# A change to a kernel

A Trainium2 kernel in Tile. Each change is traced through the code before it is run; then its result is given, and at the end why.

## The inputs

From the reference program:

~~~python
D_MODEL = 1024
BATCH = 1
SEQ = 512
DEPTH = 1
DEC_BATCH = 8
DEC_SEQ = 8
PAST_LEN = 4096
PAGE_SIZE = 128
SSM_INNER = D_MODEL
SSM_HEAD_DIM = 64
SSM_HEADS = SSM_INNER // SSM_HEAD_DIM
SSM_GROUPS = 2
SSM_STATE = 128
SSM_CONV = 4
SSM_CHUNK = 64
SSM_CONV_DIM = SSM_INNER + 2 * SSM_GROUPS * SSM_STATE
ML_HEADS = 4
ML_V_DIM = D_MODEL // ML_HEADS
ML_QK_DIM = ML_V_DIM // 2
ML_INNER = ML_HEADS * ML_V_DIM
ML_QK_WIDTH = ML_HEADS * ML_QK_DIM
ML_CHUNK = 64
MIX_WIDTH = SSM_INNER + ML_INNER
IN_WIDTH = SSM_INNER + SSM_CONV_DIM + SSM_HEADS + 2 * ML_QK_WIDTH + ML_INNER + 2 * ML_HEADS + ML_INNER
N_MEM = 256
X_HEADS = 4
X_HEAD_DIM = D_MODEL // X_HEADS
X_WIDTH = X_HEADS * X_HEAD_DIM
FFN_HIDDEN = ((8 * D_MODEL + 3 * 256 - 1) // (3 * 256)) * 256
EPS = 1e-6
kernel_name = 'hymba_ssd_mlstm_memxattn_step'
~~~

## The kernel

This version passes the check below. Parts that the changes do not touch are left out, as marked.

~~~python
from contextlib import ExitStack
import ml_dtypes
import numpy as np
import concourse.bacc as bacc
import concourse.bass as bass
import concourse.tile as tile
from concourse import mybir
from concourse.bass_utils import run_bass_kernel_spmd
F32 = mybir.dt.float32
F32R = mybir.dt.float32r
BF16 = mybir.dt.bfloat16
AF = mybir.ActivationFunctionType
ALU = mybir.AluOpType
AX = mybir.AxisListType
PSUM = bass.MemoryType.PSUM
P = 128
T = 576
TP = 512
TS = 64
NB = 8
KT = 8
# ... lines 22 to 24 left out
HALVES = [(0, 256), (256, 320)]
HCHUNKS = [CHUNKS[:2], CHUNKS[2:]]
EHALVES = [(0, 288), (288, 288)]
ECHUNKS = [[(0, 128), (128, 128), (160, 128)], [(288, 128), (416, 128), (448, 128)]]
NFFN = 22
CB = 603
CS = 515
# ... lines 32 to 88 left out
CUT = 512
# ... lines 90 to 94 left out
def build(nc, tc, ctx, I, O):
    V, A, G, S, TE = nc.vector, nc.scalar, nc.gpsimd, nc.sync, nc.tensor
    mm = TE.matmul
    cp = ctx.enter_context(tc.tile_pool(name="const", bufs=1))
    wp = ctx.enter_context(tc.tile_pool(name="weights", bufs=1))
# ... lines 100 to 106 left out
    def SL(slot, name, dt=F32, shape=(P, KT, T)):
        return big.tile(list(shape), dt, name=name, tag="s%d" % slot, bufs=1)
    def GP(name="g"):
        return pg.tile([P, 512], F32, name=name, tag="g")
    def MP(name="m"):
# ... lines 112 to 131 left out
    loads = []
    def split_w(src, n=1024, cut=CUT, acc=False, pool=None, to=None, raw=None):
        if raw is None:
            raw = wp.tile([P, 1024], F32, name="raw", tag="raw", bufs=2)
        loads.append(S.dma_start(raw[:, :n], src))
        if to:
            split(*to, raw[:, :n])
            return to
        hi, lo = [(pool or wp).tile([P, 1024], F32R, name=k, tag=k, bufs=NWX if pool else 3) for k in ("whi", "wlo")]
        A.copy(hi[:, :n], raw[:, :n])
        for e, a, b in ((V, 0, cut), (G, cut, n)):
            if b > a and e is G and acc:
                A.activation(lo[:, a:b], hi[:, a:b].bitcast(F32), AF.Copy, scale=-1.0)
                G.dma_start(lo[:, a:b], src[:, a:b], accum_op=ALU.add)
            elif b > a:
                e.tensor_tensor(lo[:, a:b], raw[:, a:b], hi[:, a:b].bitcast(F32), op=ALU.subtract)
        return hi, lo
    def split(hi, lo, src, eng=None):
        A.copy(hi, src)
        (eng or V).tensor_tensor(lo, src, hi.bitcast(F32), op=ALU.subtract)
    def gemm(ps, units, xh, xl, t0, n, k0=0, k1=None, order=None):
# ... lines 153 to 160 left out
    def gemm2(units, xh, xl, evac, name, halves=(0, 1), alloc=None, order=None, parts=HALVES):
        for i in halves:
            t0, n = parts[i]
            ps = (alloc or GP)(name)[:, :n]
            m = gemm(ps, units, xh, xl, t0, n, order=order)
            evac(t0, n, ps)
        return m
    def act(t):
        return lambda k, t0, n: t[:, k, t0:t0 + n]
# ... lines 170 to 172 left out
        ps = (alloc or BP)("ps_ss")
# ... lines 174 to 186 left out
        V.tensor_tensor(a, y, y, op=ALU.mult)
        V.scalar_tensor_tensor(a, a, -0.5, v, op0=ALU.mult, op1=ALU.mult)
        rops.append(V.scalar_tensor_tensor(r, a, 1.5, y, op0=ALU.add, op1=ALU.mult))
        return r
    def rstd_rows(rc, chunks, out, alloc=None):
        for c0 in range(0, len(chunks), 3):
# ... lines 193 to 212 left out
    def load_mem(hl, raw):
        for k in range(KT):
            A.activation(hl[:, 0, k, :], raw[:, k, :], AF.Copy, scale=PAR("g_mem", k))
            V.scalar_tensor_tensor(hl[:, 1, k, :], raw[:, k, :], PAR("g_mem", k), hl[:, 0, k, :].bitcast(F32),
                                   op0=ALU.mult, op1=ALU.subtract)
    stv = ExitStack()
    ml = stv.enter_context(tc.tile_pool(name="ml", bufs=1, reuse_waits="tile"))
    CT = ml.tile([P, 5, 104], F32, name="CT")
    cumst = ml.tile([80, T], BF16, name="cumst")
    sxst = ml.tile([68, T], BF16, name="sxst")
    mrow = ml.tile([4, TS], F32, name="mrow")
    ncum = ml.tile([P, 4, 16], F32, name="ncum")
    wend = ml.tile([P, 5, 16], F32, name="wend")
    decp = ml.tile([P, 4, 16], F32, name="decp")
    wendm = ml.tile([P, 5, 4], F32, name="wendm")
    scalem = ml.tile([P, 4, 4], F32, name="scalem")
    expnm = ml.tile([P, 4, 4], F32, name="expnm")
    xraw = SL(2, "xraw")
    uh = SL(3, "uh", F32R, (P, KT, 640))
    ul = SL(4, "ul", F32R)
    xs = SL(5, "xs")
    U, UL = act(uh), act(ul)
    rxb = ml.tile([P, T], F32, name="rxb")
    wz = ml.tile([P, 256], BF16, name="wz")
    V.memset(wz, 0.0)
    psw = MP("ps_warm")
    for _ in range(NWARM):
        mm(psw[:, 0:256], wz[:, 0:128], wz, start=True, stop=True, skip_group_check=True)
    S.dma_start(par, I["par"])
    wi = [[wp.tile([P, 1024], F32R, name=k, tag=k, bufs=3) for k in ("whi", "wlo")] for _ in range(2)]
    raws = [wp.tile([P, 1024], F32, name="raw", tag="raw", bufs=2) for _ in range(2)]
    for k in range(KT):
        if k % 2 == 0:
            c = slice(128 * k, 128 * k + 256)
            S.dma_start(raws[0][:, c], I["win"][1][:, c])
        S.dma_start(xraw[:, k, :], I["xT"][:, k, :])
        if k % 2 == 0:
            S.dma_start(raws[1][:, c], I["win"][2][:, c])
            split(wi[0][0][:, c], wi[0][1][:, c], raws[0][:, c])
        uhk = A.activation(uh[:, k, 0:T], xraw[:, k, :], AF.Copy, scale=PAR("g_pre", k))
        ulk = V.scalar_tensor_tensor(ul[:, k, :], xraw[:, k, :], PAR("g_pre", k), uh[:, k, 0:T].bitcast(F32),
                                     op0=ALU.mult, op1=ALU.subtract)
        if k % 2 == 0:
            split(wi[1][0][:, c], wi[1][1][:, c], raws[1][:, c])
    S.dma_start(c32, I["c32"])
    S.dma_start(c16, I["c16"])
    ps0 = [[GP("ps_in")[:, :n] for _, n in HALVES], [GP("ps_in")[:, :256], MP("ps_in")[:, :320]]]
# ... lines 260 to 267 left out
    with tc.issue_after(uhk.ins), tc.issue_after(ulk.ins):
        w2 = split_w(I["win"][3], cut=1024)
    st = ExitStack()
    sp = st.enter_context(tc.tile_pool(name="startp", bufs=1, reuse_waits="tile"))
    ssqx = sp.tile([P, 640], F32, name="ssqx")
    G.memset(ssqx[:, T:640], 1.0)
    with tc.high_priority(offset=300), tc.issue_after(uhk.ins), tc.issue_after(ulk.ins):
        for k in range(KT):
            last = add_sq(sp, ssqx, xraw[:, k, :], k)
    ps0.append([MP("ps_in")[:, :n] for _, n in HALVES])
    gemm(ps0[2][0], [(*w2, KT)], U, UL, 0, 256)
    stop = gemm(ps0[2][1], [(*w2, KT)], U, UL, 256, 320, 0, NSS)
    with tc.issue_after(stop.ins), tc.high_priority(offset=300):
        rx = rstd_cols([ssqx], CHUNKS, "rx")
    with tc.issue_after(ssq_mm[-1].ins):
        gemm(ps0[2][1], [(*w2, KT)], U, UL, 256, 320, NSS, KT)
    with tc.issue_after(last[0].ins):
# ... lines 285 to 287 left out
    with tc.issue_after(last[0].ins), tc.issue_after(last[1].ins):
        w3 = split_w(I["win"][4], cut=1024)
    ps0.append([BP("ps_in")[:, :256], None])
    stop = gemm(ps0[3][0], [(*w3, KT)], U, UL, 0, 256)
    with tc.issue_after(stop.ins), tc.high_priority(offset=300):
        rstd_rows(rx, CHUNKS, rxb)
    st.close()
    def in_tile(i, evac, cut=CUT):
        if i < 5:
            for (t0, n), ps in zip(HALVES, ps0[i - 1]):
                if ps is None:
                    ps = GP("ps_in")[:, :n]
                    with tc.issue_after(rows[-1].ins):
                        gemm(ps, [(*w3, KT)], U, UL, t0, n)
                evac(t0, n, xs[:, 5 + i, t0:t0 + n] if i < 3 else ps)
        else:
            with tc.issue_after(pows[0].ins), tc.issue_after(rops[0].ins):
# ... lines 305 to 311 stand in the diff
    bc = bcp.tile([P, 4, T], F32, name="bc")
    cdup = bcp.tile([16, 2, TS], F32, name="cdup")
    stgp = ExitStack()
    gp_ = stgp.enter_context(tc.tile_pool(name="gates", bufs=1, reuse_waits="tile"))
    xg = gp_.tile([68, T], F32, name="xg", tag="xg")
    gb = cp.tile([P, 1], F32, name="gb")
    mcol = cp.tile([P, 1], F32, name="mcol")
# ... lines 319 to 321 left out
    def gate_tile():
        with tc.issue_after(rops[0].ins):
            hi, lo = split_w(I["win"][0], cut=1024)
        h3, l3 = [w.rearrange("p (k c) -> p k c", c=P) for w in (hi, lo)]
        V.tensor_copy(h3[:, :, 64:104], l3[:, :, 0:40])
        for t0, n in HALVES:
            ps = GP("ps_in")[:, :n]
            for k in range(KT):
                mm(ps[0:104, :], h3[:, k, 0:104], U(k, t0, n), start=k == 0, stop=k == KT - 1, skip_group_check=True)
                mm(ps[0:40, :], h3[:, k, 0:40], UL(k, t0, n), start=False, stop=k == KT - 1, skip_group_check=True)
# ... lines 332 to 335 left out
            A.activation(xc, xc, AF.Identity, bias=gb[0:40, :], scale=C32("sgn")[0:40, :])
    st = ExitStack()
    cv = st.enter_context(tc.tile_pool(name="conv", bufs=1, reuse_waits="tile"))
    convo = cv.tile([P, 12, 27], F32, name="convo")
    cst = cv.tile([P, 12, NB, 3], F32, name="cst")
    S.dma_start(cst, I["convst"])
    def conv_tile(j, dst):
        cb = cv.tile([P, 604], F32, name="cb", tag="cb", bufs=2)
        G.memset(cb[:, 0:3], 0.0)
        sm = cb[:, CS:CB].rearrange("p (b t) -> p b t", t=11)
        G.tensor_copy(sm[:, :, 0:3], cst[:, j, :, :])
        def ev(t0, n, ps):
            V.tensor_tensor(cb[:, 3 + t0:259 + t0], ps[:, 0:256], rxb[:, t0:t0 + 256], op=ALU.mult)
            if t0:
                V.tensor_tensor(sm[:, :, 3:11], ps[:, 256:320].rearrange("p (b t) -> p b t", t=8),
# ... lines 351 to 353 left out
        G.tensor_copy(convo[:, j, 3:27].rearrange("p (b t) -> p b t", t=3), sm[:, :, 8:11])
        e = V
        ac = cv.tile([P, 604], F32, name="ac", tag="ac", bufs=2)
        A.activation(ac[:, 0:600], cb[:, 0:600], AF.Identity, scale=PAR("convw", 4 * j), bias=PAR("convb", j))
# ... lines 358 to 363 left out
    qk = SL(1, "qk")
    def qk_tile(j):
        in_tile(13 + j, lambda t0, n, ps: V.scalar_tensor_tensor(
            qk[:, j, t0:t0 + n], ps, float(P ** -0.5) if j < 4 else 1.0, rxb[:, t0:t0 + n], op0=ALU.mult, op1=ALU.mult))
# ... lines 368 to 374 left out
    S.dma_start(O["convo"], convo)
    st.close()
# ... lines 377 to 379 left out
    S.dma_start(rmask, I["rmask"])
    ig = row("ig")
    S.dma_start(ig[32:36, :], xg[36:40, :])
# ... lines 383 to 385 left out
    A.activation(e1, e1, AF.Exp, scale=-1.0)
    pl = row("pl", 36)
    V.tensor_scalar(pl, e1, L1P[9], None, op0=ALU.mult)
    for k in range(8, -1, -1):
        V.scalar_tensor_tensor(pl, pl, L1P[k], e1, op0=ALU.add, op1=ALU.mult)
    V.scalar_tensor_tensor(pl, x36, 0.0, pl, op0=ALU.max, op1=ALU.add)
# ... lines 392 to 394 left out
    V.tensor_tensor_scan(cum, rmask, la, 0.0, op0=ALU.mult, op1=ALU.add)
    r4 = slice(32, 36)
    r1 = row("r1", 100)
    with tc.issue_after(pows[0].ins):
        G.memset(r1, 0.0)
# ... lines 400 to 402 left out
    l2, gpr = row("l2", tag="e1"), row("gpr", tag="rmask")
# ... lines 404 to 419 left out
    r2 = row("r2", 4, tag="i2")
# ... lines 421 to 432 left out
        V.tensor_tensor(d1, src, bt, op=ALU.subtract)
        V.tensor_copy(bt, d1)
        A.copy(st_[32:32 + n, :], bt)
        V.tensor_tensor(d1, d1, bt, op=ALU.subtract)
# ... lines 437 to 468 left out
    st = ExitStack()
    sd = st.enter_context(tc.tile_pool(name="ssd", bufs=1, reuse_waits="tile"))
    maskp4 = C16("maskp").unsqueeze(1).to_broadcast([P, 4, P])
    def ssd_prompt(g):
        Bt, Ct = bc[:, g, :], bc[:, 2 + g, :]
        ps = MP("ps_bt")
# ... lines 475 to 478 left out
        ps = MP("ps_cb")
        for c in range(4):
            mm(ps[:, c * P:(c + 1) * P], Bt[:, c * P:(c + 1) * P], Ct[:, c * P:(c + 1) * P], start=True, stop=True,
               skip_group_check=True)
# ... lines 483 to 553 left out
    sd = st2.enter_context(tc.tile_pool(name="ssds", bufs=1, side="right", reuse_waits="tile"))
# ... lines 555 to 559 left out
        ps = BP("ps_xts")
# ... lines 561 to 564 left out
    ps = BP("ps_bts")
# ... lines 566 to 579 left out
    for g in range(2):
# ... lines 581 to 588 left out
        G.tensor_tensor(lm, lm, masks8, op=ALU.add)
# ... lines 590 to 593 left out
        for h in range(8):
            k, j = h % 2, (8 * g + h) // 2
            mm(psi[64 * k:64 * k + 64, j * TS:(j + 1) * TS], xdts[:, 8 * g + h, :], lm[:, h, :], start=True, stop=True,
               skip_group_check=True)
# ... lines 598 to 600 left out
    ps = BP("ps_eg")
# ... lines 602 to 630 left out
    ps = BP("ps_yt")
# ... lines 632 to 639 left out
    zp = stv.enter_context(tc.tile_pool(name="zp", bufs=1, reuse_waits="tile"))
# ... lines 641 to 649 left out
        for c0 in range(0, len(chunks), 2):
# ... lines 651 to 681 left out
    st = ExitStack()
    mp_ = st.enter_context(tc.tile_pool(name="mlp", bufs=1, reuse_waits="tile"))
# ... lines 684 to 691 left out
        V.tensor_tensor(d, d, ex, op=ALU.max)
# ... lines 693 to 696 left out
        V.tensor_tensor(v, d, d, op=ALU.mult)
        V.tensor_tensor(v, v, ss, op=ALU.mult)
        V.tensor_scalar(v, v, 1.0 / 256.0, EPS, op0=ALU.mult, op1=ALU.add)
        G.tensor_tensor(yy, v, C32("nhalf")[:, :n4], op=ALU.pow)
        V.tensor_tensor(a, yy, yy, op=ALU.mult)
        V.scalar_tensor_tensor(a, a, -0.5, v, op0=ALU.mult, op1=ALU.mult)
        V.scalar_tensor_tensor(a, a, 1.5, yy, op0=ALU.add, op1=ALU.mult)
        V.tensor_tensor(a, a, d, op=ALU.mult)
        return a
    for h in range(4):
# ... lines 707 to 718 left out
        for c in range(4):
            mm(pss[:, c * P:(c + 1) * P], k[:, c * P:(c + 1) * P], q[:, c * P:(c + 1) * P], start=True, stop=True,
               skip_group_check=True)
        V.tensor_tensor(dm, dm, pss, op=ALU.mult)
# ... lines 723 to 748 left out
        for dv in range(2):
# ... lines 750 to 752 left out
            A.copy(qk[:, 4 * dv + h, 0:TP], pst)
    st2 = ExitStack()
    ms = st2.enter_context(tc.tile_pool(name="mls", bufs=1, side="right", reuse_waits="tile"))
    psb = BP("ps_ds")
    pb3 = psb[:, 0:256].rearrange("p (h t) -> p h t", h=4)
    for h in range(4):
        mm(psb[:, h * TS:(h + 1) * TS], sel[:68, h:h + 1].to_broadcast([68, P]), sxst[:, TP:T], start=h == 0, stop=h == 3,
           skip_group_check=True)
    es = ms.tile([P, 4, TS], F32, name="es")
    A.activation(es, pb3, AF.Exp)
    masks4 = C16("masks")[:TS, :].unsqueeze(1).to_broadcast([TS, 4, TS])
    ds_ = ms.tile([TS, 4, TS], F32, name="ds_")
    V.tensor_tensor(ds_, pb3[:TS], CT[:TS, 4, 64:68].unsqueeze(2).to_broadcast([TS, 4, TS]), op=ALU.add)
    G.tensor_tensor(ds_, ds_, masks4, op=ALU.add)
    A.activation(ds_, ds_, AF.Exp)
    pss = BP("ps_ss")
    for h in range(4):
        mm(pss[:TS, h * TS:(h + 1) * TS], qk[:, 4 + h, TP:T], qk[:, h, TP:T], start=True, stop=True, skip_group_check=True)
# ... lines 771 to 773 left out
    for b in range(NB):
        G.tensor_tensor(qpad[:, :, b, (b % 4) * 8:(b % 4) * 8 + 8], qk[:, 0:4, TP + 8 * b:TP + 8 * b + 8],
                        es[:, :, 8 * b:8 * b + 8], op=ALU.mult)
    psk = BP("ps_ks")
    for h in range(4):
        TE.transpose(psk[:TS, h * P:(h + 1) * P], qk[:, 4 + h, TP:T], ident)
    kws = ms.tile([TS, 4, P], F32, name="kws")
    V.tensor_tensor(kws, psk[:TS, :].rearrange("p (h k) -> p h k", h=4),
                    wendm[:TS, 4, :].unsqueeze(2).to_broadcast([TS, 4, P]), op=ALU.mult)
    for hb in range(2):
        r = slice(32 * hb, 32 * hb + 32)
        kst, vst = stacks(ms, kws.rearrange("p h k -> p (h k)"), vts.rearrange("p h k -> p (h k)"), hb)
        psn = BP("ps_nh")
        for h in range(4):
            mm(psn[32 * h:32 * h + 32, 0:257], ds_[r, h, r], vt[4][r, h, 0:257], start=True, stop=False,
               tile_position=(32 * hb, 32 * h), skip_group_check=True)
        for b in range(4):
            bb = 4 * hb + b
            c0 = ms.tile([P, 4, 258], F32, name="c0", tag="t4", bufs=3)
            S.dma_start(c0, I["c0"][bb])
            for h in range(4):
                mm(psn[32 * h:32 * h + 32, 0:257], qpad[:, h, bb, :], c0[:, h, 0:257], start=False, stop=b == 3,
                   skip_group_check=True)
            km = ms.tile([96, 512], F32R, name="km", tag="km", bufs=1)
            A.activation(km, kst.bitcast(F32), AF.Copy, scale=C32("bmask")[:96, b:b + 1])
            cn = c0
            for h in range(4):
                ps = BP("ps_cu")
                mm(ps[:, 0:258], km[:, h * P:(h + 1) * P], vst[:, h * 258:(h + 1) * 258], start=True, stop=True)
                V.scalar_tensor_tensor(cn[:, h, :], c0[:, h, :], es[:, h, 8 * bb + 7:8 * bb + 8], ps[:, 0:258],
                                       op0=ALU.mult, op1=ALU.add)
            S.dma_start(O["cs"][bb], cn)
# ... lines 806 to 808 left out
        V.tensor_tensor(m4, C32("m4")[:4, :].rearrange("p (h t) -> p h t", h=4),
                        mrow[:, r].unsqueeze(1).to_broadcast([4, 4, 32]), op=ALU.mult)
# ... lines 811 to 813 left out
        A.activation(ex, psx[:, 0:1], AF.Exp, scale=-1.0)
# ... lines 815 to 820 left out
        A.copy(qk[:, :, TP + 32 * hb:TP + 32 * hb + 32], pst[:, 0:256].rearrange("p (d t) -> p d t", d=8))
    st2.close()
    st.close()
    def tmp():
        return ml.tile([P, 512], F32, name="tmp", tag="tmp", bufs=2)
    def z_evac(j):
        def ev(t0, n, ps):
            t = tmp()[:, 0:n]
            V.tensor_tensor(ps, ps, rxb[:, t0:t0 + n], op=ALU.mult)
            A.activation(t, ps, AF.Tanh, scale=0.5)
# ... lines 831 to 833 left out
            add_sq(None, ssqg[j // 4], yj, j % 4, n, t0=t0, q=t)
        return ev
    ssqg = [zp.tile([P, 640], F32, name="ssqg%d" % g) for g in range(2)]
    for g in range(2):
        G.memset(ssqg[g][:, T:640], 1.0)
    for j in range(8):
        in_tile(21 + j, z_evac(j))
# ... lines 841 to 846 stand in the diff
    def gn_stats(g):
        gn_rc[g] = ssqg[g], rstd_cols([ssqg[g]], CHUNKS, "rg%d" % g, 512.0, GP)
    def gn_apply(g):
        rb, rc = gn_rc[g]
        rb = rb[:, 0:T]
# ... lines 852 to 858 stand in the diff
    def og_evac(j):
        def ev(t0, n, ps):
            t = tmp()[:, 0:n]
            V.tensor_tensor(t, ps, rxb[:, t0:t0 + n], op=ALU.mult)
            A.activation(t, t, AF.Tanh, scale=0.5)
            hm = qk[:, 4 * (j % 2) + j // 2, t0:t0 + 256]
            V.scalar_tensor_tensor(hm, t[:, 0:256], 1.0, hm, op0=ALU.add, op1=ALU.mult)
            if t0:
                G.tensor_copy(ogs[:, j, :], t[:, 256:320])
        return ev
    GN = {0: lambda: gn_stats(0), 1: lambda: gn_stats(1), 2: lambda: gn_apply(0), 4: lambda: gn_apply(1)}
    for j in range(8):
# ... lines 871 to 886 stand in the diff
    pn.append(ctx.enter_context(tc.tile_pool(name="pn", bufs=1, space=PSUM, reuse_waits="tile")))
    def ssq_tile(name):
        ssq = ph.tile([P, 640], F32, name=name, tag="ssq", bufs=2)
        G.memset(ssq[:, T:640], 1.0)
        return ssq
    def post_rstd(i, ssq, rb, name):
        return rstd_rows(rstd_cols([ssq], HCHUNKS[i], name, alloc=B0), HCHUNKS[i], rb, B0)
    def post_add(i, f, x, rb, js=range(8), pool=True):
        t0, n = HALVES[i]
        c = slice(t0, t0 + n)
# ... lines 897 to 900 left out
    def pre_parts(i, x, h_, l_, gain, js=range(8)):
        t0, n = HALVES[i]
        c = slice(t0, t0 + n)
        for j in js:
            A.activation(h_[:, j, c], x[:, j, c], AF.Copy, scale=PAR(gain, j))
            V.scalar_tensor_tensor(l_[:, j, c], x[:, j, c], PAR(gain, j), h_[:, j, c].bitcast(F32),
                                   op0=ALU.mult, op1=ALU.subtract)
    def pre_sums(i, x, ssq, js=range(8)):
        t0, n = HALVES[i]
# ... lines 910 to 919 left out
    def weights(key, src, n=1024, pool=None, cut=CUT, acc=False):
# ... lines 921 to 925 left out
        kept.append((key, split_w(src, n, cut, acc, pool)))
# ... lines 927 to 929 left out
    f = SL(5, "f_mix")
    st = ExitStack()
    at = st.enter_context(tc.tile_pool(name="attn", bufs=1, reuse_waits="tile"))
# ... lines 933 to 935 left out
    evs, ahead = [], []
    def presplit(n):
        while ahead:
            n_, c, t_ = ahead.pop(0)
            h_ = at.tile([P, 1024], F32R, name="preh", tag="prh", bufs=1)
            with tc.issue_after(evs[-1].ins):
                A.copy(h_[:, c], t_[:, c])
            V.tensor_tensor(t_[:, c], t_[:, c], h_[:, c].bitcast(F32), op=ALU.subtract)
            G.dma_start(pre[:, n_, c], t_[:, c])
        for _ in range(n):
            n_ = turns.pop(0)
            k, j = PRE[n_]
            c = slice(512 if j == 5 else 0, 1024)
            t_ = at.tile([P, 1024], F32, name="prel", tag=("pr", "prl", "mv")[n_ % 3], bufs=1)
            G.dma_start(t_[:, c], I[{"xo": "wxo", "g": "wgate", "u": "wup"}[k]][j][:, c])
# ... lines 951 to 967 stand in the diff
            V.scalar_tensor_tensor(memh[:, 1, k, :], memraw[:, k, :], PAR("g_mem", k), memh[:, 0, k, :].bitcast(F32),
                                   op0=ALU.mult, op1=ALU.subtract)
            add_sq(ph, ssqm, memraw[:, k, :], k, 256)
    rmem = {}
    def memory_norm():
        rmem[0] = rstd_cols([ssqm], CHUNKS[:2], "rmem", alloc=B1)
        rstd_rows(rmem[0], CHUNKS[:2], rmem_b, B1)
    def o2_evac(j):
        def ev(t0, n, ps):
            fj = f[:, j, t0:t0 + n]
            V.tensor_tensor(fj, fj, ps, op=ALU.add)
            add_sq(ph, ssq, fj, j, n, t0=t0)
            evs.append(A.activation(fj, fj, AF.Copy, scale=PAR("g_pmix", j)))
# ... lines 981 to 1008 stand in the diff
    with tc.issue_after(m.ins):
        rc = rstd_cols([ssq], HCHUNKS[1], "po1", alloc=B0)
# ... lines 1011 to 1027 stand in the diff
            V.tensor_tensor(mo[:, kk, :], ps, rmem_b, op=ALU.mult)
            split(mk[:, 0, kk, :], mk[:, 1, kk, :], mo[:, kk, :], None if ws else G)
        S.dma_start(O["mk"][:, 2 * h:2 * h + 2, :], mo)
# ... lines 1031 to 1037 stand in the diff
            split(mv[:, 0], mv[:, 1], mo)
            S.dma_start(O["mv"][:, :, h * 256:(h + 1) * 256], mo)
        m = gemm_tok(I["wmv"][h], mem_act(0), mem_act(1), CHUNKS[:2], ev, units=ws)
# ... lines 1041 to 1047 stand in the diff
        def ev(t0, n, ps):
            c = slice(t0, t0 + 256)
            A.copy(qh[:, j, c], ps[:, 0:256])
            V.tensor_tensor(ql[:, j, c], ps[:, 0:256], qh[:, j, c].bitcast(F32), op=ALU.subtract)
            if t0:
# ... lines 1053 to 1067 stand in the diff
                t = 2 * tp + t2
                o = pss[:, t2 * 256:(t2 + 1) * 256]
                for kk in range(2):
                    j = 2 * h + kk
                    a_, b_ = qh[:, j, t * P:(t + 1) * P], ql[:, j, t * P:(t + 1) * P]
                    mm(o, a_, mk[:, 0, kk, :], start=kk == 0, stop=False, skip_group_check=True)
                    mm(o, b_, mk[:, 0, kk, :], start=False, stop=False, skip_group_check=True)
                    mm(o, a_, mk[:, 1, kk, :], start=False, stop=kk == 1, skip_group_check=True)
            V.reduce_max(mx[:, 2 * tp:2 * tp + 2], pss.rearrange("p (a m) -> p a m", a=2), axis=AX.X)
            V.tensor_tensor(mx[:, 2 * tp:2 * tp + 2], mx[:, 2 * tp:2 * tp + 2], nscol[:, 2 * tp:2 * tp + 2], op=ALU.mult)
            for t2 in range(2):
                t = 2 * tp + t2
                A.activation(pr[:, t, :], pss[:, t2 * 256:(t2 + 1) * 256], AF.Exp, scale=scol[:, t:t + 1],
                             bias=mx[:, t:t + 1], accum_out=sm[:, t:t + 1])
            c2 = slice(2 * tp, 2 * tp + 2)
            V.reciprocal(sm[:, c2], sm[:, c2])
            (V if tp else G).tensor_tensor(pr[:, c2], pr[:, c2], sm[:, c2].unsqueeze(2).to_broadcast([P, 2, 256]),
                                           op=ALU.mult)
        return pr
    def attn_values(h, pr, mv):
        prh = at.tile([P, 2, 512], F32R, name="prh", tag="prh", bufs=1)
        prl = at.tile([P, 2, 512], F32R, name="prl", tag="prl", bufs=1)
        for m in range(2):
            pst = MP("ps_pt")
            for t in range(4):
                TE.transpose(pst[:, t * P:(t + 1) * P], pr[:, t, m * P:(m + 1) * P], ident)
            split(prh[:, m, :], prl[:, m, :], pst)
        for dv in range(2):
            j = 2 * h + dv
            pso = MP("ps_ov")
            cc = slice(dv * P, (dv + 1) * P)
# ... lines 1099 to 1102 left out
            split(oh[:, j, 0:TP], ol[:, j, 0:TP], pso)
    kv = [s5[:, 1024 * i:1024 * i + 1024] for i in range(3)]
    turn = [0]
    def cached(src):
        t_ = kv[turn[0] % len(kv)].rearrange("p (h m) -> p h m", h=4)
        turn[0] += 1
        S.dma_start(t_, src)
        return t_
    def pick(dst, hb, src, lhs, name):
        for pair in range(2):
            ps = (B0, B1)[pair](name)
            for b2 in range(2):
                b = 2 * pair + b2
                o = ps[:, 256 * b2:256 * b2 + 256]
                for d in range(2):
                    t_ = cached(src[4 * hb + b, :, d])
                    for h in range(4):
                        mm(o[32 * h:32 * h + 32, :], lhs(h, d), t_[:, h, :], start=d == 0, stop=d == 1,
                           skip_group_check=True)
            for b2 in range(2):
                b = 2 * pair + b2
                o = ps[:, 256 * b2:256 * b2 + 256]
                if b == 0:
                    V.tensor_scalar(dst, o, C32("bmask")[:, 0:1], None, op0=ALU.mult)
                else:
                    V.scalar_tensor_tensor(dst, o, C32("bmask")[:, b:b + 1], dst, op0=ALU.mult, op1=ALU.add)
# ... lines 1129 to 1136 stand in the diff
        V.reciprocal(sm, sm)
        V.tensor_scalar(pr, pr, sm, None, op0=ALU.mult)
        pst = (B0, B1)[hb]("ps_pts")
        for m in range(2):
            TE.transpose(pst[:, m * P:(m + 1) * P], pr[:, m * P:(m + 1) * P], ident)
        A.copy(pt, pst[:, 0:256])
    def attn_samples_v(hb):
        pt, ot = s5[:, 3584 + 256 * hb:3840 + 256 * hb], s5[:, 4096 + 256 * hb:4352 + 256 * hb]
        tt = slice(TP + 32 * hb, TP + 32 * hb + 32)
        pick(ot, hb, I["vc"], lambda h, m: pt[:, m * P + 32 * h:m * P + 32 * h + 32], "ps_os")
# ... lines 1147 to 1153 left out
        V.tensor_tensor(ol4, p4, oh4.bitcast(F32), op=ALU.subtract)
    mk, m = mem_key(3, wm[:2])
    with tc.issue_after(m.ins):
        rc = rstd_cols([ssq], HCHUNKS[0], "po0", alloc=B0)
    mv, m = mem_value(3, wm[2:])
    with tc.issue_after(m.ins):
# ... lines 1160 to 1169 left out
    with tc.issue_after(m.ins):
        rc2[1] = rstd_cols([ssq2], HCHUNKS[1], "p21", alloc=B1)
    m = xq(5, 1)
    with tc.issue_after(m.ins):
        rstd_rows(rc2[1], HCHUNKS[1], rb2, B1)
    m = xq(6, 1)
    with tc.issue_after(m.ins):
        rc2[0] = rstd_cols([ssq2], HCHUNKS[0], "p20", alloc=B1)
    m = xq(7, 1)
    with tc.issue_after(m.ins):
# ... lines 1180 to 1182 left out
    V.tensor_tensor(qsm, qsm, rb2[:, TP:T].unsqueeze(1).to_broadcast([P, 8, TS]), op=ALU.mult)
    last = None
    for h in range(3, -1, -1):
        xq(2 * h + 1, 0)
        xq(2 * h, 0)
        if last:
            mk = mem_key(h)
            attn_values(*last)
        pr = attn_scores(h, mk)
# ... lines 1192 to 1199 left out
    st.close()
    bx = ctx.enter_context(tc.tile_pool(name="bx", bufs=1, reuse_waits="tile"))
    wxs = ExitStack()
    wx = wxs.enter_context(tc.tile_pool(name="wx", bufs=1, reuse_waits="tile"))
    f = SL(4, "f_xo")
    ssq = ssq_tile("ssqxo")
    def xo(j, i, pool=None):
        t0, n = EHALVES[i]
        ps, w = GP("ps_xo")[:, :n], weights(("xo", j), I["wxo"][j], pool=pool, cut=1024)
        def step(k0, k1):
# ... lines 1210 to 1213 left out
            return m, A.activation(f[:, j, t0:t0 + n], ps, AF.Copy, scale=PAR("g_postx", j))
        return step
    u3h = SL(3, "u3h", F32R)
    u3l = SL(5, "u3l", F32R)
# ... lines 1218 to 1222 left out
    E = [slice(t0, t0 + n) for t0, n in EHALVES]
# ... lines 1224 to 1230 left out
        W[key] = wp.tile([P, 1024], F32, name="raw", tag="raw", bufs=2)
        S.dma_start(W[key], src)
    def cast(key, low, pool=None):
        hi, lo = [(pool or wp).tile([P, 1024], F32R, name=k, tag=k, bufs=NWX if pool else 3) for k in ("whi", "wlo")]
# ... lines 1235 to 1243 left out
    def product(key, bank, i, k, xh, xl, order=None):
        t0, n = EHALVES[i]
# ... lines 1246 to 1250 left out
        ps = alloc("ps_ss")
        for c, (t0, _) in enumerate(ECHUNKS[i]):
# ... lines 1253 to 1260 left out
        V.tensor_tensor(a, y, y, op=ALU.mult)
        V.scalar_tensor_tensor(a, a, -0.5, v, op0=ALU.mult, op1=ALU.mult)
        V.scalar_tensor_tensor(r, a, 1.5, y, op0=ALU.add, op1=ALU.mult)
        R[name] = r
    def root_rows(name, i, alloc):
        ps = alloc("ps_rb")
        for c, (t0, n) in enumerate(ECHUNKS[i]):
# ... lines 1268 to 1280 left out
        V.tensor_tensor(c, c, o, op=ALU.add)
# ... lines 1282 to 1304 left out
        ps = B[("xo", j), 1]
# ... lines 1306 to 1313 left out
    for n_, j in enumerate(XO1):
# ... lines 1315 to 1358 left out
    for n_, (key, p) in enumerate(order):
# ... lines 1360 to 1368 left out
        V.tensor_tensor(out, a, b, op=ALU.subtract)
    blocks = {}
    def parts(n_):
        k = 5 if n_ < 3 else 1
        if k not in blocks:
            blocks[k] = bx.tile([P, 16, 288], F32R, name="b5", tag="b5") if k == 5 else SL(1, "b1", F32R, (P, 16, 288))
        return [blocks[k][:, 4 * m:4 * m + 4, :] for m in ((2, 3), (0, 1), (0, 1), (2, 3))[n_ - 1]]
# ... lines 1376 to 1379 left out
        V.tensor_tensor(lo, src, hi.bitcast(F32), op=ALU.subtract)
# ... lines 1381 to 1383 left out
    for n_, p, q, src in ((3, 17.95, 18.8, B12), (4, 18.85, 19.25, B21), (1, 21.05, 21.45, B11), (2, 21.5, 22.3, B22)):
# ... lines 1385 to 1391 left out
    class Pair:
        def __init__(s, j, up, hh, hl):
            s.j, s.up, s.hh, s.hl = j, up, hh, hl
            s.src = I["wup" if up else "wgate"]
            s.r1 = wp.tile([P, 1024], F32, name="raw", tag="raw", bufs=2)
            S.dma_start(s.r1, s.src[j])
        def load(s):
            s.r2 = fp.tile([P, 1024], F32, name="rawx", tag="rawx", bufs=2)
            S.dma_start(s.r2, s.src[s.j + 1])
            s.l1 = fp.tile([P, 1024], F32R, name="wacc", tag="wacc", bufs=2)
            s.low(s.l1, s.r1, s.j)
        def low(s, out, raw, j, c=slice(0, 1024)):
# ... lines 1404 to 1408 left out
        def high1(s):
            s.h1 = wp.tile([P, 1024], F32R, name="whi", tag="whi", bufs=3)
# ... lines 1411 to 1414 left out
        def parts2(s):
            s.h2, s.l2 = [wp.tile([P, 1024], F32R, name=k, tag=k, bufs=3) for k in ("whi", "wlo")]
# ... lines 1417 to 1420 left out
        def place3(s):
            s.h3, s.l3 = [wp.tile([P, 1024], F32R, name=k, tag=k, bufs=3) for k in ("whi", "wlo")]
# ... lines 1423 to 1429 left out
        def factor(s, w):
            if w == 6:
                return s.h4, K3(s.l3[:, LB])
            t_ = [getattr(s, k + "123"[w // 2]) for k in "hl"]
# ... lines 1434 to 1438 left out
        def bank(s):
            return (MP if s.up else GP)("ps_u" if s.up else "ps_g")[:, :288]
        def mul(s, ps, w, b, start=True):
            fh, fl = s.factor(w)
            for k in range(4):
                wh, wl = fh[:, k, :], fl[:, k, :]
                mm(ps, wh, b[0][:, k, :], start=start and k == 0, stop=False, skip_group_check=True)
                mm(ps, wh, b[1][:, k, :], start=False, stop=False, skip_group_check=True)
                m = mm(ps, wl, b[0][:, k, :], start=False, stop=k == 3, skip_group_check=True)
            return m
        def done(s, a, i, ps, more=None):
# ... lines 1450 to 1455 left out
            if more is not None:
                t_ = ct[:, 1, :]
# ... lines 1458 to 1462 left out
        def early(s):
            s.x, y = s.bank(), s.bank()
            s.mul(s.x, 0, b11)
            c = cc[:, 0:288]
            A.copy(c, s.x)
            s.mul(y, 1, b21)
            s.done(0, 0, y, c)
        def mid(s):
            s.mul(s.x, 2, parts(2), False)
            s.c2, c3 = ct[:, 0, :], cc[:, 288:576]
            s.ev2 = A.copy(s.c2, s.x)
            s.z = s.bank()
            s.mul(s.z, 3, parts(1))
            s.mul(s.x, 4, parts(3), False)
            s.ev3 = A.copy(c3, s.x)
            s.done(1, 1, s.z, c3)
        def late(s):
            s.mul(s.x, 5, parts(4), False)
            s.done(1, 0, s.x)
            s.mul(s.z, 6, b22, False)
            s.done(0, 1, s.z, s.c2)
# ... lines 1484 to 1498 left out
        t0, n = HALVES[i]
        return gemm(ps, [(*w, nk)], act(hh), act(hl), t0, n, k0, k1)
    def down_chunk(c, nk, order, last, w_of, evac):
        ps, n1 = {}, nk - 2
# ... lines 1503 to 1506 left out
        for n_, (j, i) in enumerate(order[:3]):
# ... lines 1508 to 1510 left out
        for n_, (j, i) in enumerate(order):
# ... lines 1512 to 1515 left out
        t0, n = HALVES[i]
        A.copy(f2[:, j, t0:t0 + n], ps)
    def ev_add(n_, j, i, ps, m):
        t0, n = HALVES[i]
        V.tensor_tensor(f2[:, j, t0:t0 + n], f2[:, j, t0:t0 + n], ps, op=ALU.add)
    pp = []
    for n_ in range(2):
        at_(14.0 + n_ / 10, lambda n_: pp.append(Pair(4, n_, *H)), n_)
    for p, n_, step in ((19.05, 0, "load"), (19.1, 1, "load"), (21.9, 0, "sums"), (22.05, 0, "high1"), (22.6, 0, "diffs"),
                        (23.0, 0, "place3"), (23.05, 0, "parts2"), (23.9, 1, "sums"), (24.1, 0, "parts3"),
                        (24.45, 0, "parts4"), (24.48, 0, "early"), (24.97, 1, "high1"), (25.0, 0, "mid"),
                        (25.4, 1, "diffs"), (26.05, 1, "parts2"), (26.48, 1, "early"), (27.5, 0, "late"),
                        (28.05, 1, "place3"), (28.1, 1, "parts3"), (28.45, 1, "parts4"), (28.5, 1, "mid")):
        at_(p, lambda n_, step: getattr(pp[n_], step)(), n_, step)
    plan.sort()
    with tc.manual_schedule(engines={TE.engine, A.engine, V.engine, G.engine, S.engine}):
# ... lines 1532 to 1535 left out
        fp = ctx.enter_context(tc.tile_pool(name="ffn", bufs=1, reuse_waits="tile"))
        gt = fp.tile([P, 8, 288], F32, name="gt")
        sw = fp.tile([P, 1024], F32, name="sw")
# ... lines 1539 to 1558 left out
    def w_of(j):
        if j not in kept:
            src = I["wdown"][j, :, 2048:2816]
            raw = fp.tile([P, 1024], F32, name="rawx", tag="rawx", bufs=2) if j % 2 else None
# ... lines 1563 to 1565 left out
        t0, n = HALVES[i]
        fj = f2[:, j, t0:t0 + n]
        V.tensor_tensor(fj, fj, ps, op=ALU.add)
        e = add_sq(ph, ssqf, fj, n_, n, t0=t0)
        A.activation(fj, fj, AF.Copy, scale=PAR("g_postffn", j))
# ... lines 1571 to 1577 left out
        n, ps = len(chunks), B0("ps_ss")
        for c, (t0, _) in enumerate(chunks):
# ... lines 1580 to 1588 left out
        V.tensor_tensor(a, y, y, op=ALU.mult)
        V.scalar_tensor_tensor(a, a, -0.5, v, op0=ALU.mult, op1=ALU.mult)
        V.scalar_tensor_tensor(r, a, 1.5, y, op0=ALU.add, op1=ALU.mult)
# ... lines 1592 to 1594 left out
        for c, (t0, n) in enumerate(HCHUNKS[1]):
# ... lines 1596 to 1602 left out
        V.tensor_tensor(fj, fj, tail[j], op=ALU.add)
# ... lines 1604 to 1606 left out
        A.activation(fj, fj, AF.Copy, scale=PAR("g_postffn", j))
# ... lines 1608 to 1612 left out
        V.tensor_tensor(c, c, o, op=ALU.add)
# ... lines 1614 to 1626 left out
    parts = [(c, d) for c in range(2) for d in range(2)]
# ... lines 1628 to 1633 left out
    def x_rows(i):
        if i % 2 == 0:
            xr.append(wp.tile([P, 2, 4, P], F32, name="raw", tag="raw", bufs=2))
# ... lines 1637 to 1643 left out
        V.scalar_tensor_tensor(o, ft[i], rc, o, op0=ALU.mult, op1=ALU.add)
# ... lines 1645 to 1647 left out
        (A if i in (1, 3) else S).dma_start(O["y0"][c, :, 4 * d:4 * d + 4, :], xt[i][0])
# ... lines 1649 to 1676 left out
def pack(inp):
# ... lines 1678 to 1719 left out
    c0 = np.zeros((NB, P, 4, 258), f)
    c0[..., 0:256] = i["state_mlstm_c"][0].transpose(0, 2, 1, 3)
    c0[..., 256] = i["state_mlstm_n"][0].transpose(0, 2, 1)
# ... lines 1723 to 1730 left out
def unpack(r):
    y = np.concatenate([r["y0"].reshape(256, 1024), r["y1"].transpose(2, 1, 0).reshape(320, 1024)], 0)
    mk = r["mk"].transpose(2, 1, 0).reshape(1, 1, 256, 4, 256)
# ... lines 1734 to 1746 left out
def kernel(**inputs):
    arrays = pack(inputs)
    nc = bacc.Bacc("TRN2", target_bir_lowering=False, num_devices=1)
    I = {k: nc.dram_tensor(k, v.shape, mybir.dt.from_np(v.dtype), kind="ExternalInput").ap() for k, v in arrays.items()}
# ... lines 1751 to 1756 left out
~~~

## The check

Each version is built for the chip and then run in the instruction-level simulator with its race detector on. The run must end, and the outputs must be finite and agree with the reference within bounds. A version can fail by a data race, a semaphore race, a deadlock, NaN or inf, wrong values, a read of memory that it has not written, or a refusal by the build. The simulator fills memory that was never written with NaN and refuses most reads of bytes that still belong to an earlier tile. Tile gives a tile its slot at its first write; tiles of one tag take their slots in the order in which the code first writes them, while other ready work may be reordered; a deadlock over slots is found when the kernel is built. The race detector takes semaphore waits and drains, with what follows from them, as order. Queue order serves between TensorE's matmuls and transposes, except in the row-tile case below; on another engine it does not order a compute instruction's write after an earlier compute instruction's read, whatever the distance. It also counts as data races, when nothing orders them, two engines on one PSUM bank and 32-partition quadrant, reads included; two matmuls from different row tiles of one tiling mode into one bank and quadrant; and two Pool instructions in which different Q7 cores both read or both write the same 16 partitions, the cores being counted from each operand's start partition. A wait on an engine's compute instruction covers its earlier compute instructions. Most reads of SBUF or PSUM bytes last written under another tensor's name are refused, padding included.

## Change 1, to the kernel above

~~~diff
--- before.py
+++ after.py
@@ -305,7 +305,7 @@
                 w = split_w(I["win"][i], cut=cut, acc=True)
             gemm2([(*w, KT)], U, UL, evac, "ps_in")
     vts = ml.tile([P, 4, 258], F32, name="vts")
-    ghalf = ml.tile([P, KT], F32, name="ghalf")
+    ghalf = cp.tile([P, KT], F32, name="ghalf")
     V.tensor_scalar(ghalf, PAR("g_ml"), 0.5, None, op0=ALU.mult)
     stb = ExitStack()
     bcp = stb.enter_context(tc.tile_pool(name="bcp", bufs=1, reuse_waits="tile"))
@@ -841,6 +841,8 @@
     big0 = ctx.enter_context(tc.tile_pool(name="big0", bufs=1, side="right", reuse_waits="tile"))
     def SL0(name, dt=F32R):
         return big0.tile([P, KT, T], dt, name=name, tag="s0", bufs=1)
+    wk = ExitStack()
+    wq = wk.enter_context(tc.tile_pool(name="wq", bufs=1, side="right", reuse_waits="tile"))
     mixs_h = SL0("mixs_h")
     mixs_l = SL(2, "mixs_l", F32R)
     gn_rc = {}
@@ -852,7 +854,16 @@
         rstd_rows(rc, CHUNKS, rb, GP)
         for j in range(4 * g, 4 * g + 4):
             V.scalar_tensor_tensor(y[:, j, :], y[:, j, :], PAR("g_ssm", j), rb, op0=ALU.mult, op1=ALU.mult)
-            split(mixs_h[:, j, :], mixs_l[:, j, :], y[:, j, :])
+        if g == 0:
+            split(*ablock(0, 0), Y[0][0])
+            G.tensor_tensor(Y[0][0], Y[0][1], Y[0][0], op=ALU.subtract)
+            split(*ablock(0, 1), Y[0][0])
+    EH = [slice(t0, t0 + n) for t0, n in EHALVES]
+    Y = [[y[:, 4 * k:4 * k + 4, c] for c in EH] for k in range(2)]
+    def ablock(k, i):
+        return [t_[:, 4 * k:4 * k + 4, EH[i]] for t_ in (mixs_h, mixs_l)]
+    def cblock(k, i):
+        return [t_[:, 4 * k:4 * k + 4, EH[i]] for t_ in (mixm_h, mixm_l)]
     mixm_h = SL(3, "mixm_h", F32R)
     mixm_l = SL(4, "mixm_l", F32R)
     ogs = ml.tile([P, KT, TS], F32, name="ogs")
@@ -871,16 +882,10 @@
         in_tile(29 + j, og_evac(j))
         if j in GN:
             GN[j]()
-    for j in range(8):
-        hm = qk[:, 4 * (j % 2) + j // 2, 0:TP]
-        A.activation(mixm_h[:, j, 0:TP], hm, AF.Copy, scale=ghalf[:, j:j + 1])
-        V.scalar_tensor_tensor(mixm_l[:, j, 0:TP], hm, ghalf[:, j:j + 1], mixm_h[:, j, 0:TP].bitcast(F32),
-                               op0=ALU.mult, op1=ALU.subtract)
     o4 = ogs.rearrange("p (h d) t -> p h d t", d=2)
     for d in range(2):
-        V.scalar_tensor_tensor(o4[:, :, d], o4[:, :, d], 1.0, qk[:, 4 * d:4 * d + 4, TP:T], op0=ALU.add, op1=ALU.mult)
-    V.tensor_tensor(ogs, ogs, ghalf.unsqueeze(2).to_broadcast([P, KT, TS]), op=ALU.mult)
-    split(mixm_h[:, :, TP:T], mixm_l[:, :, TP:T], ogs)
+        hm = qk[:, 4 * d:4 * d + 4, TP:T]
+        V.scalar_tensor_tensor(hm, o4[:, :, d], 1.0, hm, op0=ALU.add, op1=ALU.mult)
     stv.close()
     ph = ctx.enter_context(tc.tile_pool(name="rows", bufs=1, reuse_waits="tile"))
     spb.close()
@@ -951,17 +956,99 @@
             ahead.append((n_, c, t_))
     turns = list(range(len(PRE)))
     memh = at.tile([P, 2, KT, 256], F32R, name="memhl")
-    memraw = SL(1, "memraw", F32, (P, KT, 256))
     rmem_b = at.tile([P, 256], F32, name="rmem_b")
     ssqm, ssq = ssq_tile("ssqm"), ssq_tile("ssqo")
-    for j in range(8):
-        gemm2([(*split_w(I["wout"][j, 0], cut=1024), KT)], act(mixs_h), act(mixs_l),
-              lambda t0, n, ps: evs.append(A.copy(f[:, j, t0:t0 + n], ps)), "ps_o1")
-        presplit(1 if j else 2)
-        if j > 3:
-            k2 = slice(2 * j - 8, 2 * j - 6)
-            with tc.issue_after(loads[-1].ins):
-                S.dma_start(memraw[:, k2, :], I["memT"][:, k2, :])
+    class Mix:
+        def __init__(s, j):
+            s.j = j
+            s.r1 = wp.tile([P, 1024], F32, name="raw", tag="raw", bufs=2)
+            s.r2 = wq.tile([P, 1024], F32, name="rawx", tag="rawx", bufs=2)
+            for m, r in enumerate((s.r1, s.r2)):
+                loads.append(S.dma_start(r, I["wout"][j + m, 0]))
+            s.h1, s.l1 = s.parts()
+            split(s.h1, s.l1, s.r1)
+            t_ = wq.tile([P, 1024], F32, name="sw", tag="sw")
+            G.tensor_tensor(t_[:, QB], s.r2[:, QA], s.r2[:, QB], op=ALU.add)
+            G.tensor_tensor(t_[:, QA], t_[:, QB], s.r1[:, QA], op=ALU.subtract)
+            s.h2, s.l2 = s.parts()
+            split(s.h2, s.l2, t_)
+            G.tensor_tensor(s.r2[:, QA], s.r1[:, QA], s.r2[:, QA], op=ALU.subtract)
+            s.h3, s.l3 = s.parts()
+            split(s.h3, s.l3, s.r2)
+            G.tensor_tensor(s.r1[:, QB], s.r1[:, QB], t_[:, QA], op=ALU.subtract)
+            s.h4, s.l4 = [wq.tile([P, 512], F32R, name=k, tag=k) for k in ("h4", "l4")]
+            split(s.h4, s.l4, s.r1[:, QB])
+        def parts(s):
+            return [wp.tile([P, 1024], F32R, name=k, tag=k, bufs=3) for k in ("whi", "wlo")]
+        def bank(s):
+            return (MP if s.j % 4 else GP)("ps_o1")[:, :288]
+        def mul(s, ps, w, b, start=True):
+            fh, fl = ((s.h1, s.l1), (s.h2, s.l2), (s.h3, s.l3), (s.h4, s.l4))[w // 2]
+            c0 = 4 * (w % 2)
+            for k in range(4):
+                c = slice((c0 + k) * P, (c0 + k + 1) * P)
+                mm(ps, fh[:, c], b[0][:, k, :], start=start and k == 0, stop=False, skip_group_check=True)
+                mm(ps, fh[:, c], b[1][:, k, :], start=False, stop=False, skip_group_check=True)
+                m = mm(ps, fl[:, c], b[0][:, k, :], start=False, stop=k == 3, skip_group_check=True)
+            return m
+        def out(s, a, i):
+            return f[:, s.j + a, EH[i]]
+        def keep(s, a, i, ps):
+            evs.append(A.copy(s.out(a, i), ps))
+        def plus(s, a, i, ps):
+            V.tensor_tensor(s.out(a, i), s.out(a, i), ps, op=ALU.add)
+        def early(s):
+            s.x, z = s.bank(), s.bank()
+            s.mul(s.x, 0, ablock(0, 0))
+            s.keep(0, 0, s.x)
+            s.mul(z, 1, ablock(1, 0))
+            s.plus(0, 0, z)
+        def mid(s):
+            s.mul(s.x, 2, cblock(1, 0), False)
+            s.keep(0, 1, s.x)
+            s.z = s.bank()
+            s.mul(s.z, 3, ablock(0, 1))
+            s.mul(s.x, 4, cblock(1, 1), False)
+            s.keep(1, 1, s.x)
+            s.plus(1, 1, s.z)
+        def late(s):
+            s.mul(s.x, 5, cblock(0, 1), False)
+            s.keep(1, 0, s.x)
+            s.mul(s.z, 6, ablock(1, 1), False)
+            s.plus(0, 1, s.z)
+    QA, QB = slice(0, 512), slice(512, 1024)
+    def mixm(k, i):
+        for j in range(4 * k, 4 * k + 4):
+            hm, g_ = qk[:, 4 * (j % 2) + j // 2, EH[i]], ghalf[:, j:j + 1]
+            h_, l_ = mixm_h[:, j, EH[i]], mixm_l[:, j, EH[i]]
+            A.activation(h_, hm, AF.Copy, scale=g_)
+            V.scalar_tensor_tensor(l_, hm, g_, h_.bitcast(F32), op0=ALU.mult, op1=ALU.subtract)
+    split(*ablock(1, 0), Y[1][0])
+    V.tensor_tensor(Y[0][0], Y[1][1], Y[0][0], op=ALU.subtract)
+    split(*cblock(1, 0), Y[0][0])
+    G.tensor_tensor(Y[1][0], Y[1][0], Y[0][0], op=ALU.subtract)
+    V.tensor_tensor(Y[0][1], Y[1][1], Y[0][1], op=ALU.subtract)
+    split(*cblock(1, 1), Y[0][1])
+    pr_ = [Mix(0)]
+    pr_[0].early()
+    split(*cblock(0, 1), Y[1][0])
+    split(*ablock(1, 1), Y[1][1])
+    pr_.append(Mix(2))
+    pr_[1].early()
+    presplit(2)
+    pr_[0].mid()
+    pr_[0].late()
+    pr_[1].mid()
+    mixm(0, 0)
+    for n_ in (2, 3):
+        presplit(2)
+        pr_.append(Mix(2 * n_))
+        pr_[n_].early()
+        pr_[n_ - 1].late()
+        pr_[n_].mid()
+    presplit(2)
+    mixm(1, 0)
+    mixm(1, 1)
     def memory(ks):
         for k in ks:
             A.activation(memh[:, 0, k, :], memraw[:, k, :], AF.Copy, scale=PAR("g_mem", k))
@@ -981,28 +1068,40 @@
         return ev
     def out2(j, i):
         return gemm2([(*weights(("o", j), I["wout"][j, 1], cut=1024), KT)], act(mixm_h), act(mixm_l), o2_evac(j), "ps_o2", [i])
-    x = SL(1, "x1")
-    S.dma_start(x[:, 0:4, :], I["xT"][:, 0:4, :])
-    S.dma_start(x[:, 4:8, :], I["xT"][:, 4:8, :])
-    u2h = SL(3, "u2h", F32R)
-    u2l = SL(4, "u2l", F32R)
     rb, rb2 = rb_tile("po_rb"), rb_tile("p2_rb")
     ssq2 = ssq_tile("ssq2")
-    wmh, wml = SL0("wmh").rearrange("p k t -> p (k t)"), SL(2, "wml", F32R).rearrange("p k t -> p (k t)")
-    wm = [(wmh[:, 1024 * i:1024 * i + 1024], wml[:, 1024 * i:1024 * i + 1024]) for i in range(4)]
     def wm_split(i):
         split_w(I["wmk"][6 + i] if i < 2 else I["wmv"][3][:, i - 2, :], to=wm[i])
     def chain2(i, js):
         for j in js:
             post_add(i, f, x, rb, [j], False)
             pre_parts(i, x, u2h, u2l, "g_prex", [j])
-    for j in range(4):
+    out2(0, 0)
+    pr_[3].late()
+    out2(1, 0)
+    mixm(0, 1)
+    wk.close()
+    memraw = SL(1, "memraw", F32, (P, KT, 256))
+    for k in range(0, 8, 2):
+        with tc.issue_after(loads[-1].ins):
+            S.dma_start(memraw[:, k:k + 2, :], I["memT"][:, k:k + 2, :])
+    out2(0, 1)
+    out2(1, 1)
+    presplit(2)
+    wmh, wml = SL0("wmh").rearrange("p k t -> p (k t)"), SL(2, "wml", F32R).rearrange("p k t -> p (k t)")
+    wm = [(wmh[:, 1024 * i:1024 * i + 1024], wml[:, 1024 * i:1024 * i + 1024]) for i in range(4)]
+    wm_split(0)
+    wm_split(1)
+    for j in range(2, 4):
         out2(j, 1)
         out2(j, 0)
-        presplit(j < 3)
-        memory(range(2 * j, 2 * j + 2))
+        presplit(2 * (j < 3))
+        memory(range(4 * j - 8, 4 * j - 4))
         wm_split(j)
     memory_norm()
+    x = SL(1, "x1")
+    S.dma_start(x[:, 0:4, :], I["xT"][:, 0:4, :])
+    S.dma_start(x[:, 4:8, :], I["xT"][:, 4:8, :])
     for j in range(4, 8):
         out2(j, 1)
     m = out2(7, 0)
@@ -1011,17 +1110,20 @@
     m = out2(6, 0)
     with tc.issue_after(m.ins):
         rstd_rows(rc, HCHUNKS[1], rb, B0)
+    u2h = SL(3, "u2h", F32R)
+    u2l = SL(4, "u2l", F32R)
     chain2(1, range(0, 4))
     out2(5, 0)
     chain2(1, range(4, 8))
     out2(4, 0)
     rc2 = {}
+    aq = st.enter_context(tc.tile_pool(name="attn2", bufs=1, reuse_waits="tile"))
     s5 = SL(5, "kva", F32, (P, 4608))
     def mem_act(i):
         return lambda k, t0, n: memh[:, i, k, t0:t0 + n]
     def mem_key(h, ws=None):
-        mk = at.tile([P, 2, 2, 256], F32R, name="mk", tag="mk", bufs=1)
-        mo = at.tile([P, 2, 256], F32, name="mko", tag="mo", bufs=2)
+        mk = aq.tile([P, 2, 2, 256], F32R, name="mk", tag="mk", bufs=1)
+        mo = aq.tile([P, 2, 256], F32, name="mko", tag="mo", bufs=2)
         for kk in range(2):
             ps = GP("ps_mk")[:, 0:256]
             m = gemm(ps, [(*(ws[kk] if ws else split_w(I["wmk"][2 * h + kk])), KT)], mem_act(0), mem_act(1), 0, 256)
@@ -1031,7 +1133,7 @@
         return (mk, m) if ws else mk
     def mem_value(h, ws=None):
         mv = at.tile([P, 2, 2, 256], F32R, name="mv", tag="mv", bufs=1)
-        mo = at.tile([P, 2, 256], F32, name="mvo", tag="mo", bufs=2)
+        mo = aq.tile([P, 2, 256], F32, name="mvo", tag="mo", bufs=2)
         def ev(_, ps):
             for c in range(2):
                 A.activation(mo[:, c, :], ps[:, c * 256:(c + 1) * 256], AF.Copy, scale=rmem[0][:, c:c + 1])
@@ -1041,7 +1143,7 @@
         return (mv, m) if ws else mv
     qh = SL0("qh")
     ql = SL(2, "ql", F32R)
-    qsm = at.tile([P, 8, TS], F32, name="qsm")
+    qsm = aq.tile([P, 8, TS], F32, name="qsm")
     def xq(j, i):
         return gemm2([(*weights(("xq", j), I["wxq"][j], cut=1024 if i else CUT), KT)], act(u2h), act(u2l), q_evac(j), "ps_xq", [i])
     def q_evac(j):
@@ -1053,15 +1155,15 @@
                 A.copy(qsm[:, j, :], ps[:, 256:320])
         return ev
     oh, ol = qh, ql
-    scol = at.tile([P, 4], F32, name="scol")
-    nscol = at.tile([P, 4], F32, name="nscol")
+    scol = aq.tile([P, 4], F32, name="scol")
+    nscol = aq.tile([P, 4], F32, name="nscol")
     def score_cols(i):
         V.tensor_scalar(scol[:, 2 * i:2 * i + 2], rc2[i][:, 0:2], 1.0 / 16.0, None, op0=ALU.mult)
         V.tensor_scalar(nscol[:, 2 * i:2 * i + 2], rc2[i][:, 0:2], -1.0 / 16.0, None, op0=ALU.mult)
     def attn_scores(h, mk):
         pr = at.tile([P, 4, 256], F32, name="pr", tag="pr", bufs=1)
-        mx = at.tile([P, 4], F32, name="mx", tag="mx", bufs=2)
-        sm = at.tile([P, 4], F32, name="sm", tag="sm", bufs=2)
+        mx = aq.tile([P, 4], F32, name="mx", tag="mx", bufs=2)
+        sm = aq.tile([P, 4], F32, name="sm", tag="sm", bufs=2)
         for tp in range(2):
             pss = MP("ps_at")
             for t2 in range(2):
@@ -1129,8 +1231,8 @@
     def attn_samples_k(hb):
         pr, pt = s5[:, 3072 + 256 * hb:3328 + 256 * hb], s5[:, 3584 + 256 * hb:3840 + 256 * hb]
         pick(pr, hb, I["kc"], lambda h, d: qsm[:, 2 * h + d, 32 * hb:32 * hb + 32], "ps_sa")
-        mx = at.tile([P, 1], F32, name="mxs")
-        sm = at.tile([P, 1], F32, name="sms")
+        mx = aq.tile([P, 1], F32, name="mxs")
+        sm = aq.tile([P, 1], F32, name="sms")
         V.reduce_max(mx, pr, axis=AX.X)
         V.tensor_scalar(mx, mx, -1.0 / 16.0, None, op0=ALU.mult)
         A.activation(pr, pr, AF.Exp, scale=1.0 / 16.0, bias=mx, accum_out=sm)
~~~

### Trace

1. The diff, hunk by hunk.
- `ghalf` moves from pool `ml` to `cp`.
- New right-side pool `wq` under stack `wk`.
- `gn_apply`: the per-j split of `y` goes. For g == 0 come two block splits and an in-place Pool subtract. New `EH`, `Y`, `ablock` (s0/s2), `cblock` (s3/s4).
- The `mixm` fill goes; the sample gate is written into `qk[..., TP:T]`.
- The `ps_o1` loop becomes class `Mix`, a seven-product scheme: tags `raw`, `whi`, `wlo`, `rawx`, `sw`, `h4`, `l4`, banks of `GP`/`MP`, width 288. New `mixm(k, i)`.
- `memraw`, `wmh/wml`, `x`, `u2h/u2l` and the `out2` calls are reordered; `wk.close()`.
- New pool `aq` takes `mk`, `mo`, `qsm`, `scol`, `nscol`, `mx`, `sm`, `mxs`, `sms`.

2. Right-hand blocks. Let y0, y1 be k-tiles 0–3 and 4–7, and a, b be `EH[0]` = 0:288 and `EH[1]` = 288:576. In `gn_apply(0)`: ablock(0,0) = y0a. `Y[0][0]` becomes S1 = y0b − y0a, and ablock(0,1) = S1. Later: ablock(1,0) = y1a. `Y[0][0]` becomes S2 = y1b − S1, and cblock(1,0) = S2. `Y[1][0]` becomes y1a − S2, stored in cblock(0,1). `Y[0][1]` becomes y1b − y0b, stored in cblock(1,1). ablock(1,1) = y1b. Each operand is read in code order before its overwrite. Does `gn_apply(0)` see `Y`? `Y` is bound before the loop calls `GN[2]`, so the name resolves.

3. Weight blocks. r1 = [A11|A12], r2 = [A21|A22], each half 4×128 columns. `t_[QB]` = A21+A22 = T1, and `t_[QA]` = T1 − A11 = T2. r2[QA] becomes A11 − A21 = T3, after its earlier read. r1[QB] becomes A12 − T2 = T4, after `split(s.h1, s.l1, s.r1)`. Factor w: 0 A11, 1 A12, 2 T2, 3 T1, 4 T3, 5 A22, 6 T4. For w = 6, c0 = 0 gives columns 0:512, which fits the `[P, 512]` tile.

4. Do the products give the old `f`?
- out(0,0) = A11·y0a + A12·y1a, as wanted.
- U2 = A11·y0a + T2·S2, kept in out(0,1).
- U3 = U2 + T3·(y1b − y0b); out(1,1) = U3 + T1·S1. With scalars A11=1, A12=2, A21=3, A22=4 and y0a=5, y0b=6, y1a=7, y1b=8: S1=1, S2=7, T1=7, T2=6, T3=−2, T4=−4. U2=47, U3=43, out(1,1)=50=3·6+4·8.
- out(1,0) = 43 + 4·(7−7) = 43 = 15+28.
- out(0,1) = 47 + 7 − 32 = 22 = 6+16.
All four agree. Each factor is formed in fp32 and split hi/lo as before, so the error grows only by a small factor.

5. PSUM accumulation. `s.mul(s.x, 2, ..., False)` adds onto `s.x` after `A.copy` read it. The Trainium skill, "PSUM — Partial Sum Buffer", states that `last_mm` leaves the bits set until the next `first_mm` matmul covering that bank × quadrant, and that hardware allows a synchronised read mid-group. Its warning about two open groups concerns one bank; `x` and `z` are separate live tiles. In `mid`, `s.keep(1, 1, s.x)` on ScalarE and `s.plus(1, 1, s.z)` on VectorE touch different banks, and both write `f`, which orders them. 288 columns fit in 512.

6. PSUM slots. `s.j % 4` puts Mix 0 and 4 on `GP`, Mix 2 and 6 on `MP`. Per Mix, at most x and one z are live: early's z is released by `plus(0, 0)` before mid's z. Mix 6 holds two `MP` tiles until `pr_[3].late()`, while `out2(0, 0)` takes `GP`, which Mix 4 freed in `pr_[2].late()`. The `bufs` of these pools are left out; `ps0` takes three `GP` and three `MP` tiles before any `in_tile` evacuation in the printed lines, and two suffice here.

7. Can `whi`/`wlo` (bufs=3) cycle? Mix 0 fills all three slots.
- Mix 2 h1 needs Mix 0 h1, freed by `pr_[0].early()`.
- Mix 2 h2 needs Mix 0 h2, freed in `pr_[0].mid()`, and h3 needs `late()`. Both come later in the code than `Mix(2)`, but they read only Mix 0 weights and the blocks of step 2, all written earlier.
- `pr_[0].mid()` sits after `pr_[1].early()`, which needs only Mix 2 h1.
- In the loop, `Mix(4)` h3 and `h4` (one slot) need `pr_[1].late()`, which needs only Mix 2 weights. Mix 6 repeats this with `pr_[2].late()`.
- `out2(0, 0)` needs Mix 6 h1, already free.
Mix 2's ScalarE copies into h3/h4 precede the `keep` copies they wait on in code. Tile gives the slot at first write and may reorder other ready work, so `keep` can issue first. The remaining edge is `tc.issue_after(evs[-1].ins)` in `presplit`; it points at a `keep` or, after `out2`, at an `o2_evac` activation that precedes it and waits on no `presplit` tile. No cycle follows from the printed lines.

8. `raw`, `rawx`, `sw`. r1 is released only after `split(s.h4, s.l4, s.r1[:, QB])`. Mix 4's r1 takes Mix 0's slot, whose h4 had a free slot. Mix 6's r1 needs Mix 2's h4 split, which follows `pr_[0].late()`. `sw` has one slot, last read by the T4 subtract, which waits on no slot. The chain is acyclic.

9. s3/s4 writers against readers.
- cblock(1,0) is last read in `pr_[3].mid()`, and `mixm(1, 0)` follows the loop. The same holds for cblock(1,1).
- cblock(0,0) is never a scratch block, so `mixm(0, 0)` is free to run early.
- cblock(0,1) is last read in `pr_[3].late()`, and `mixm(0, 1)` follows it.
- `out2(0, 0)` and `out2(1, 0)` read columns 0:256 of all eight k. These lie inside `EH[0]`, written by `mixm(0, 0)` and `mixm(1, 0)`.
- Half 1 (256:576) is first read by `out2(0, 1)`, after `mixm(0, 1)`.
- `o2_evac(0)` reads f[0, 0:256], finished by Mix 0; f[6], f[7] finish in `pr_[3].late()`.

10. Gate values. Head h, part d sits at `qk[4d + h]`; `o4[:, :, d]` has j = 2h + d, matching `4 * (j % 2) + j // 2`. `mixm` then scales all 576 columns by `ghalf[:, j]`, alive in `cp` after `stv.close()`.

11. Big slots. `memraw` takes s1 after the last `mixm` read of `qk`; `x` takes it after `memory` covers 0–3 (j=2) and 4–7 (j=3). `wm_split` runs 0, 1, 2, 3, after `pr_[3].late()` frees s0/s2. Could `y` share s5 with `f = SL(5, "f_mix")`? The definition of `y` is left out. `Y` is last read by `split(*ablock(1, 1), Y[1][1])`, which needs no write of `f`, so a shared slot only delays `keep(0, 0)`.

12. `presplit` turns. Old: 2 + 7 + 3 = 12. New: 2 + 4 + 2 + 2 + 2 + 0 = 12, and the last `presplit(0)` drains `ahead`. With n = 2 the tags `n_ % 3` differ.

13. Space and legality. `wq` adds 8 + 4 + 2 + 2 = 16 KiB per partition while `ml` is open. The total cannot be formed from printed lines. `aq` opens after `wk.close()`. Pool operands are all SBUF at partition 0; the two consecutive Pool writes of `t_` stay on the same cores' partitions, and Tile orders the dependency.

14. Weighing. The arithmetic, the coverage and the turn count close. The open risks are SBUF room for `wq` (H) and a slot cycle on `whi`/`h4` (D); neither follows from a printed line. The riskiest new access is `mixm(0, 1)` over cblock(0,1), closed by `pr_[3].late()` standing before it and `out2(0, 1)` after it. The forecast is a pass.

Verdict before the run: it passes the check (chance of passing: 62 in 100).

### Result

The version passed the check.

## Why change 1 passed

A near version produced NaN or inf:

~~~text
NonfiniteError: pre_4880 has 65536 nan elements, 100%
~~~

From that version to this one:

~~~diff
--- before.py
+++ after.py
@@ -1096,5 +1096,5 @@
         out2(j, 1)
         out2(j, 0)
-        presplit(j < 3)
+        presplit(2 * (j < 3))
         memory(range(4 * j - 8, 4 * j - 4))
         wm_split(j)
~~~

The fragile place is the `presplit` count. Each turn does `turns.pop(0)`, loads a weight into `t_` and queues it on `ahead`. The next call's `while ahead:` writes the low part with `G.dma_start(pre[:, n_, c], t_[:, c])`. A block of `pre` is written only if its turn is popped and then drained.

The rule comes from the code: the calls must pop every entry of `turns = list(range(len(PRE)))`. The old calls popped 2 + 7 + 3 = 12. The new ones pop 2 before `pr_[0].mid()`, 2 + 2 in the `n_` loop, 2 after it, 2 after `out2(1, 1)`, and 2 at j = 2 through `presplit(2 * (j < 3))`, which makes 12. At j = 3 the call is `presplit(0)`, which only drains.

The near version kept `presplit(j < 3)`. The loop is now `range(2, 4)`, so it yields 1 + 0 instead of the old 1 + 1 + 1 + 0, and the total is 11. The last turn is never popped and its block of `pre` keeps the simulator's NaN fill. The message reports `pre_4880` with 65536 NaN elements, 100%; 65536 = 128 × 512, likely the half-width `c = slice(512 if j == 5 else 0, 1024)`. `PRE` and the reader of `pre` are left out. On a chip that read would return stale bytes (not run).

The trace in hindsight. Step 12 decided it: it counted 12 `presplit` turns before and after, and the near version with 11 failed on `pre`. One claim of step 8 is false: `sw` is not freed by a reader that waits on no slot. `split(s.h2, s.l2, t_)` also reads `t_` and waits for a `whi`/`wlo` slot, and the T4 subtract overwrites `s.r1[:, QB]` only after `split(s.h1, s.l1, s.r1)`, which waits for one too. The chain stays acyclic, because those slots are freed by the `early()` and `mid()` of the previous `Mix`. Step 12 matched the old total without seeing `PRE`, which is left out. Step 6 rested on unprinted `bufs` of the `GP` and `MP` pools, step 11 on the unprinted slot of `y`, and step 7 on Tile issuing the `keep` copies ahead of ScalarE copies that wait for a slot. The result settles the two open doubts of step 14: `wq` fits in SBUF, and the build finds no slot cycle on `whi` or `h4`.

To carry over. When a change shortens or moves loops that call a helper popping from a fixed work list, add up the pops over all call sites with the new ranges. Check that the total equals the old one and that a final call drains what is queued.
